# A change to a kernel

A Trainium2 kernel in raw Bass. Each change is traced through the code before it is run; then its result is given, and at the end why.

## The inputs

From the reference program:

~~~python
D_MODEL = 1024
BATCH = 1
SEQ = 512
DEPTH = 2
GRID_W = 64
CTX_LEN = 256
CHUNK = 64
EPS = 1e-6
N_MOD = 6
HY_WIDTH = D_MODEL // 4
HY_ORDER = 2
HY_SHORT = 3
HY_EMB = 33
HY_HIDDEN = 64
HY_FAST_DECAY = 0.3
HY_SLOW_DECAY = 1.5
HY_TARGET = 1e-2
GDN_HEADS = D_MODEL // 256
GDN_DK = 128
GDN_DV = 128
GDN_SHORT = 3
RET_HEADS = D_MODEL // 256
RET_DK = 64
RET_DV = 64
ROPE_BASE = 10000.0
MIX_WIDTH = HY_WIDTH + GDN_HEADS * GDN_DV + RET_HEADS * RET_DV
FFN_HIDDEN = ((8 * D_MODEL + 3 * 256 - 1) // (3 * 256)) * 256
IN_SIZES = (
    3 * HY_WIDTH,
    2 * GDN_HEADS * GDN_DK + GDN_HEADS * GDN_DV,
    GDN_HEADS * GDN_DV,
    2 * GDN_HEADS,
    2 * GDN_HEADS,
    RET_HEADS * RET_DK,
    RET_HEADS * RET_DK,
    RET_HEADS * RET_DV,
    RET_HEADS * RET_DV,
)
IN_WIDTH = sum(IN_SIZES)
kernel_name = 'hybrid_hyena_gdn_retention_dit'
~~~

The reference program's inputs, by name, type and shape:

~~~text
x: float32 [1, 512, 1024]
c: float32 [1, 1024]
ctx: float32 [1, 256, 1024]
c_ctx: float32 [1024]
mod_w: float32 [2, 1024, 6144]
mod_b: float32 [2, 6144]
norm1_g: float32 [2, 1024]
w_in: float32 [2, 1024, 3856]
hy_conv_w: float32 [2, 3, 768]
hy_conv_b: float32 [2, 768]
hy_f_w1: float32 [2, 33, 64]
hy_f_b1: float32 [2, 64]
hy_f_freq1: float32 [2, 64]
hy_f_w2: float32 [2, 64, 64]
hy_f_b2: float32 [2, 64]
hy_f_freq2: float32 [2, 64]
hy_f_w3: float32 [2, 64, 1024]
hy_bias: float32 [2, 2, 256]
gdn_conv_w: float32 [2, 3, 1536]
gdn_a_log: float32 [2, 2, 4]
gdn_dt_bias: float32 [2, 2, 4]
gdn_norm_g: float32 [2, 128]
ret_decay_logit: float32 [2, 2, 4]
w_out: float32 [2, 1024, 1024]
norm2_g: float32 [2, 1024]
ffn_w_in: float32 [2, 1024, 5632]
ffn_w_out: float32 [2, 2816, 1024]
final_norm_g: float32 [1024]
~~~

## The kernel

This version passes the check below. Parts that the changes do not touch are left out, as marked.

~~~python
import math
from contextlib import ExitStack
import numpy as np
import concourse.bass as bass
from concourse import mybir
F32 = mybir.dt.float32
BF16 = mybir.dt.bfloat16
F32R = mybir.dt.float32r
ALU = mybir.AluOpType
ACT = mybir.ActivationFunctionType
P = 128
D = 1024
DC = D // P
CTX = 256
LAT = 512
TOK = CTX + LAT
DEPTH = 2
FF = 2816
FC = FF // P
HYW = 256
HEADS = 4
# ... lines 22 to 24 left out
SEG = {"ctx": (0, CTX), "lat": (CTX, LAT)}
BLK = 2048
RING = 3
HY_COL, QKV_COL, Z_COL, AB_COL = 0, 768, 2304, 2816
RQ_COL, RK_COL, RV_COL, RG_COL = 2832, 3088, 3344, 3600
N_MODB, N_OUTB, N_FIB, N_FOB = 24, 4, FC, 2 * DC
IN_BLOCKS = [HY_COL, HY_COL + 256, HY_COL + 512, RQ_COL, RK_COL, RV_COL, RG_COL] \
    + [QKV_COL + 256 * i for i in range(6)] + [Z_COL, Z_COL + 256]
N_INB = len(IN_BLOCKS)
MODB, N1G, N2G, FNG = 0, 48, 56, 64
HCW, HCB, GCW, GNG = 72, 90, 96, 132
ALOG, DTB, RLOG, EPSC, EPSQ = 136, 144, 152, 160, 161
NPAR = 164
# ... lines 38 to 47 left out
WORK = 22528
# ... lines 49 to 51 left out
W_QKV, W_G, W_GRAW, W_GSQ = 0, 9216, 9216, 9216 + 3 * 772
# ... lines 53 to 57 left out
    def did(self, key=None):
        self.n += 1
        if key is not None:
            self.values[(self.name, key)] = self.n
        return self.sem, 1
    def at(self, *key):
        return self.sem, self.values.get((self.name, key[0] if len(key) == 1 else key), 1)
def backbone(nc, values, tokens, cond, weights, w_ab, layer_params, filter_params, mats, level_masks,
             tab_lat, tab_ctx, win_lat, win_ctx, zpos, ret_tab, rope_tab, out):
    with ExitStack() as stack:
# ... lines 68 to 72 left out
        ring = sb("ring", [P, RING, BLK])
# ... lines 74 to 76 left out
        hT = sb("hT", [P, DC, TOK])
        mix = sb("mix", [P, DC, TOK])
        work = sb("work", [P, WORK])
        def over(name, shape, at):
            return nc.alloc_sbuf_tensor_at(name, shape, F32R, offset=area + 4 * at)
        hid = [over("hid_hi", [P, FC, LAT], DC * 2 * LAT), over("hid_lo", [P, FC, LAT], DC * 2 * LAT + FC * LAT)]
        hmod = [over("hmod_hi", [P, DC, LAT], 0), over("hmod_lo", [P, DC, LAT], DC * LAT)]
# ... lines 84 to 90 stand in the diff
                    nc.alloc_sbuf_tensor_at("in_lo", [P, 2, DC * P], F32R, offset=tmp_at)]
        mat = sb("mat", [P, 8, P])
        lev = sb("lev", [P, 2, P + 64 * (NLEV - 1)], BF16)
        par = sb("par", [P, NPAR])
# ... lines 95 to 103 left out
        ps = stack.enter_context(nc.psum_tensor("ps", [P, 8, 512], F32))
# ... lines 105 to 108 left out
        def wk(at, *shape):
            n = int(np.prod(shape))
            v = work[:, at:at + n]
            if len(shape) == 2:
                return v.rearrange("p (a b) -> p a b", b=shape[1])
            if len(shape) == 3:
                return v.rearrange("p (a b c) -> p a b c", b=shape[1], c=shape[2])
            return v
        ident = mat[:, IDENT, :]
        ones = mat[:, ONES, :]
        eps = par[:, EPSC:EPSC + 1]
        epsq = par[:, EPSQ:EPSQ + 1]
        landed = [semaphore(f"weights_landed_{i}") for i in range(RING)]
# ... lines 122 to 129 left out
        S = {(e, p): Steps(semaphore(f"{e}_{p}_steps"), f"{e}_{p}", values) for e in engines for p in PARTS}
# ... lines 131 to 139 left out
        def stages():
            for l in range(DEPTH):
# ... lines 142 to 151 left out
                yield "gdn_proj", l
                yield "gdn", l
                yield "gdn_out", l
                yield "out", l
                for seg in (("lat", "ctx") if l == 0 else ("lat",)):
                    yield "norm2_" + seg, l
                    yield "ffn_in_" + seg, l
# ... lines 159 to 166 stand in the diff
        N_LAYER = N_MODB + N_INB + N_OUTB + N_FIB + N_FOB
        OFFSET = {"mod": 0, "in": N_MODB, "out": N_MODB + N_INB, "fi": N_MODB + N_INB + N_OUTB,
                  "fo": N_MODB + N_INB + N_OUTB + N_FIB}
        STREAM, POSITION = [], {}
        for l_ in range(DEPTH):
            for part, count in (("mod", N_MODB), ("in", N_INB), ("out", N_OUTB)):
                for i in range(count):
                    POSITION[l_, part, i] = len(STREAM)
                    STREAM.append(N_LAYER * l_ + OFFSET[part] + i)
            for s_ in (("lat", "ctx") if l_ == 0 else ("lat",)):
                for part, count in (("fi", N_FIB), ("fo", N_FOB)):
                    for i in range(count):
                        POSITION[l_, part + "_" + s_, i] = len(STREAM)
                        STREAM.append(N_LAYER * l_ + OFFSET[part] + i)
        def block_no(l, part, i):
            return POSITION[l, part, i]
        PIECES = [(n, m) for l_ in range(DEPTH)
                  for part, first, count in [("mod", 0, N_MODB), ("in", 7, N_INB), ("out", 0, N_OUTB)]
                  + [(p_ + "_" + s_, 0, c_)
                                                          for s_ in (("lat", "ctx") if l_ == 0 else ("lat",))
                                                          for p_, c_ in (("fi", N_FIB), ("fo", N_FOB))]
                  for n in (POSITION[l_, part, i] for i in range(first, count)) for m in range(2)]
        PIECE = {p_: q for q, p_ in enumerate(PIECES)}
        OF_MOD = {POSITION[l_, "mod", i] for l_ in range(DEPTH) for i in range(N_MODB)}
        OF_IN = {POSITION[l_, "in", i] for l_ in range(DEPTH) for i in range(7, N_INB)}
        OF_ROWS = {POSITION[l_, "fo_" + s_, i] for l_ in range(DEPTH)
                   for s_ in (("lat", "ctx") if l_ == 0 else ("lat",)) for i in range(N_FOB)}
        def piece(q):
# ... lines 195 to 201 stand in the diff
                raw = ring[:, n % RING, P * k0:P * k1].rearrange("p (k c) -> p k c", c=P)
            else:
                k0, k1 = 0, DC
                raw = ring[:, n % RING, :].rearrange("p (k c) -> p k c", k=DC)[:, :, P * m:P * m + P]
            parts = [w[:, q % 2, 0:P * (k1 - k0)].rearrange("p (k c) -> p k c", c=P)
                     for w in (in_parts if n in OF_IN else wpart)]
            return n, k0, k1 - k0, raw, parts
        def wait_block(eng, n):
            eng.wait_ge(landed[n % RING], 16 * (n // RING + 1))
        def segs(l, both=False):
            return ["lat", "ctx"] if (l == 0 or both) else ["lat"]
# ... lines 213 to 249 left out
        def ret_out(s, p):
            w = SEG[s][1]
            at = W_P if p else W_RM
            v = work[:, at:at + 4 * 512].rearrange("p (i t) -> p i t", i=4)
            return [v[:, i, 0:w] for i in range(4)]
        def units_of(l, c):
            at = sum(len(segs(l, both=(k >= 4))) for k in range(c))
            return list(enumerate(segs(l, both=(c >= 4)), at))
        def squares():
# ... lines 259 to 268 stand in the diff
            return 1 - n if n < 2 else CHUNKS + 1 - n
        def need_o(l, n):
            return l < DEPTH - 1 or n >= 2
        def flat(v):
# ... lines 273 to 283 left out
        oacc = hTf[:, 0:4 * TOK].rearrange("p (h t) -> p h t", t=TOK)
# ... lines 285 to 298 left out
        def _(sp):
# ... lines 300 to 302 left out
            for n, at in enumerate(STREAM):
                if n == 2 * RING:
                    sp.dma_start(xT[:, :, :], tokens).then_inc(tokens_in, 16)
                if n >= RING:
                    if (n - RING, 1) in PIECE:
                        sp.wait_ge(*S["vector", "proj"].at("lo", PIECE[n - RING, 1]))
                    else:
                        sp.wait_ge(*S["tensor", "proj"].at("block", n - RING))
                sp.dma_start(ring[:, n % RING, :], weights[at, :, :]).then_inc(landed[n % RING], 16)
            sp.wait_ge(*S["vector", "proj"].at("final", 7))
            sp.dma_start(out, hT[:, :, CTX:TOK]).then_inc(stored, 16)
            sp.wait_ge(stored, 16)
        @block.tensor
        def _(pe):
            T = S["tensor", "proj"]
            V = S["vector", "proj"]
            A = S["scalar", "proj"]
            def mod(l):
# ... lines 321 to 330 left out
                for b in range(N_MODB):
# ... lines 332 to 334 left out
                    for m in range(2):
                        q = PIECE[n, m]
                        k0, kc, parts = piece(q)[1], piece(q)[2], piece(q)[4]
# ... lines 338 to 344 left out
                        mm.then_inc(*T.did(("piece", q)))
# ... lines 346 to 353 left out
            def norm(name, l, sgs):
                for s in sgs:
                    t0, w = SEG[s]
                    for k in range(DC):
                        pe.wait_ge(*A.at(name, l, s, "sq", k))
                        sq = norm_area(name, s)[:, k, :]
# ... lines 360 to 376 stand in the diff
                    wait_block(pe, n)
                    for m in range(2):
                        ss = sgs_of(item)
                        for s in ss:
                            free = evac(item - 3, s) if item >= 3 and s in sgs_of(item - 3) else None
# ... lines 382 to 389 stand in the diff
                        lambda i, s: A.at("hy", l, i, s))
            def ret_proj(l):
                both = lambda i: segs(l, both=(i in (2, 3)))
                columns("ret", l, "in", (3, 4), both, hT, lambda i, s: A.at("ret", l, i, s))
                n = block_no(l, "in", 5)
                wait_block(pe, n)
                wv = ring[:, n % RING, :].rearrange("p (k c) -> p k c", c=256)
# ... lines 397 to 407 left out
                for m in range(2):
                    for s in segs(l):
                        item = 4 + m
                        free = A.at("ret", l, item - 3, s) if s in both(item - 3) else None
                        product("ret", l, item, m, n, s, hT, DC, free)
                T.values[(T.name, ("block", n))] = T.n
            def gdn_proj(l):
                def between(i):
                    if i == 1:
                        gate_sums(l)
                    if 3 <= i < 11:
                        head_norm(l, i - 3)
                both = lambda i: segs(l, both=(4 <= i < 12))
                for item in range(16):
                    q = PIECE[block_no(l, "in", 7 + item // 2), item % 2]
                    pe.wait_ge(*V.at("lo", q))
                    for s in both(item):
# ... lines 425 to 427 left out
                        split_product(q, ps[:, item % 3 + (0 if s == "lat" else 3), 0:w],
                                      lambda b, k: hpart[b][:, k, t0:t0 + w], 0,
                                      made=(lambda k: A.at("hT_hi", l, k), lambda k: V.at("hT_lo", l, k))
# ... lines 431 to 433 left out
            def split_product(q, out_, src, k_at, start=True, stop=True, made=None):
                n, k0, kc, raw, parts = piece(q)
                for i, (a, b) in enumerate(((1, 0), (0, 1), (0, 0))):
                    for k in range(kc):
                        if made is not None and i < 2:
                            pe.wait_ge(*made[b](k))
                        mm = pe.matmul(out_, parts[a][:, k, :], src(b, k_at + k), start=(start and i == 0 and k == 0),
                                       stop=(stop and i == 2 and k == kc - 1))
                return mm
            def out_proj(l):
                for item in range(DC):
                    q = PIECE[block_no(l, "out", item // 2), item % 2]
                    pe.wait_ge(*V.at("lo", q))
                    for s in segs(l):
# ... lines 448 to 450 left out
                        split_product(q, ps[:, item % 3 + (0 if s == "lat" else 3), 0:w],
                                      lambda b, k: mixp[b][:, k, t0:t0 + w], 0,
                                      made=(lambda k: A.at("mix_hi", l, k), lambda k: V.at("mix_lo", l, k))
# ... lines 454 to 456 left out
            def ffn_in(l, s):
                w = SEG[s][1]
                for item in range(2 * FC):
                    q = PIECE[block_no(l, "fi_" + s, item // 2), item % 2]
                    pe.wait_ge(*V.at("lo", q))
                    if item >= 6:
                        pe.wait_ge(*(V if item % 2 else A).at("fi", l, s, item - 6))
                    split_product(q, ps[:, item % 6, 0:w], lambda b, k: hmod[b][:, k, 0:w], 0,
                                  made=(lambda k: A.at("h_hi", l, s, k), lambda k: V.at("h_lo", l, s, k))
                                  if item == 0 else None)\
                        .then_inc(*T.did(("fi", l, s, item)))
                    T.values[(T.name, ("piece", q))] = T.n
            def ffn_out(l, s):
                w = SEG[s][1]
                for item in range(DC):
                    for part in range(4):
                        q = PIECE[block_no(l, "fo_" + s, 2 * item + part // 2), part % 2]
# ... lines 474 to 481 stand in the diff
            def filters(l, s):
                L = SEG[s][1]
                nt = L // P
                o = 0 if s == "lat" else 1536
# ... lines 486 to 507 left out
                pe.wait_ge(tables_in, tables_count(("mod" if s == "lat" else "filter_ctx"), l))
                pe.wait_ge(*VH.at(l, s, "bias"))
# ... lines 510 to 566 left out
            def retention(l):
# ... lines 568 to 609 left out
                for s in segs(l):
                    w = SEG[s][1]
                    for p in range(2):
                        oc, cc, sq, rs = ret_out(s, p)
# ... lines 614 to 617 left out
                    for p in range(2):
                        oc, cc, sq, rs = ret_out(s, p)
# ... lines 620 to 623 left out
            TG, VG, AG, GG = (S[e, "gdn"] for e in engines)
# ... lines 625 to 648 left out
            def gdn(l):
# ... lines 650 to 697 left out
                for n in range(CHUNKS + 1):
                    m = n - 1
                    for d in range(2):
                        if m >= 1:
# ... lines 702 to 707 left out
                            four(bank(d, 0), lambda h: G[d]["kbg"][:, h, :], lambda h: G[d]["Y"][:, h, :])\
                                .then_inc(*TG.did((l, m, d, "wT")))
                    for d in range(2):
                        if n < CHUNKS:
# ... lines 712 to 714 left out
                            turned(bank(d, 3), lambda h: G[d]["L"][:, h, :]).then_inc(*TG.did((l, n, d, "LT")))
                    if m >= 0:
                        for d in range(2):
# ... lines 718 to 725 left out
                            mm.then_inc(*TG.did((l, m, d, "vn")))
                        for d in range(2):
# ... lines 728 to 731 left out
                            if need_o(l, m):
# ... lines 733 to 737 left out
                                mm.then_inc(*TG.did((l, m, d, "o")))
                            four(bank(d, 3), lambda h: g["kg"][:, h, :], lambda h: g["vn"][:, h, :])\
                                .then_inc(*TG.did((l, m, d, "upd")))
                    if n == CHUNKS:
                        break
                    for d in range(2):
# ... lines 744 to 746 left out
                        turned(bank(d, 0), lambda h: qkv[:, 4 + h, cs]).then_inc(*TG.did((l, n, d, "k")))
# ... lines 748 to 750 left out
                    between = {1: (v_turned, 0), 2: (gates, 0), 3: (attn_turned, 0), 4: (decay, 1), 5: (gram, 1), 6: (scores, 1)}
                    for i in range(1, NLEV):
                        part, ahead = between.get(i, (None, 0))
                        for d in range(2):
# ... lines 755 to 760 left out
                            mm.then_inc(*TG.did((l, n, d, "P", i)))
                        if part and n + ahead < CHUNKS:
                            part(n + ahead, 0)
                        for d in range(2):
# ... lines 765 to 769 left out
                            for h in range(HEADS):
                                mm = pe.matmul(bank(d, 2)[:, 64 * h:64 * h + 64], g["Y"][:, h, :],
                                               g["P"][:, 64 * h:64 * h + 64], start=True, stop=True)
                            mm.then_inc(*TG.did((l, n, d, "XP", i)))
                        if part and n + ahead < CHUNKS:
                            part(n + ahead, 1)
# ... lines 776 to 791 stand in the diff
                elif stage == "norm1":
                    norm("norm1", l, ["lat", "ctx"])
                elif stage == "filter_ctx":
                    for _ in filters(l, "ctx"):
                        pass
                elif stage == "hy_proj":
# ... lines 798 to 822 left out
        def _(act):
            T, V, A, G = (S[e, "proj"] for e in engines)
            TH, VH, AH, GH = (S[e, "hyena"] for e in engines)
            TR, VR, AR, GR = (S[e, "ret"] for e in engines)
            TG, VG, AG, GG = (S[e, "gdn"] for e in engines)
# ... lines 828 to 831 left out
            def norm(name, l, sgs):
# ... lines 833 to 840 left out
                for s in sgs:
                    t0, w = SEG[s]
                    act.wait_ge(*T.at(name, l, s))
                    act.activation(rstd[:, t0:t0 + w], ps[:, 0 if s == "lat" else 1, 0:w], ACT.Sqrt,
                                   bias=eps, scale=1.0 / D).then_inc(*A.did((name, l, s, "sqrt")))
# ... lines 846 to 848 left out
                for s in sgs:
                    t0, w = SEG[s]
                    e = 0 if s == "lat" else 1
                    for k in range(DC):
# ... lines 853 to 858 left out
                        else:
                            act.activation(h, h, ACT.Identity, bias=shift).then_inc(*A.did((name, l, s, "h", k)))
# ... lines 861 to 869 left out
            def hy_proj(l):
# ... lines 871 to 884 left out
            def gdn_proj(l):
                qkv = wk(W_QKV, 12, TOK)
                act.wait_ge(*G.at("halo", l, "gd"))
                def silu(i):
                    act.wait_ge(*V.at("gd", l, i, "conv"))
                    ss = segs(l, both=(i >= 4))
                    lo = min(SEG[s][0] for s in ss)
                    act.activation(qkv[:, i, lo:TOK], qkv[:, i, lo:TOK], ACT.Silu).then_inc(*AG.did(("gds", l, i)))
                q0 = PIECE[block_no(l, "in", 7), 0]
# ... lines 894 to 911 left out
                for i in range(12, 16):
                    if i < 15:
                        split_hi(q0 + i + 1)
                    for s in segs(l):
                        t0, w = SEG[s]
                        act.wait_ge(*T.at("gd", l, i, s))
                        act.activation(mix[:, 2 + i - 12, t0:t0 + w], ps[:, i % 3 + (0 if s == "lat" else 3), 0:w],
                                       ACT.Silu).then_inc(*A.did(("gd", l, i, s)))
                    if i == 12:
                        silu(11)
# ... lines 922 to 933 stand in the diff
            def out_proj(l):
                q0 = PIECE[block_no(l, "out", 0), 0]
                split_hi(q0)
                for k in range(2, 6):
# ... lines 938 to 943 left out
                        square("norm2", l, "lat", item - 2)
                act.wait_ge(*V.at("out", l, DC - 1, "lat"))
                square("norm2", l, "lat", DC - 1)
            def ffn_in(l, s):
# ... lines 948 to 954 stand in the diff
                        if i >= 2:
                            act.wait_ge(*V.at("fi", l, s, item - 3))
                        act.activation(tmp[:, i % 2, 0:w], ps[:, item % 6, 0:w], ACT.Silu)\
                            .then_inc(*A.did(("fi", l, s, item)))
                    else:
                        act.wait_ge(*V.at("fi", l, s, item))
                        act.activation(hid[0][:, i, 0:w], tmp[:, 2 + i % 2, 0:w], ACT.Copy)\
# ... lines 962 to 978 stand in the diff
                    act.activation(modrow[:, b % 2, :], ps[0:4, b % 2, 0:256], ACT.Copy)\
                        .then_inc(*A.did(("modrow", l, b)))
                    if b in FILTERS_ACT:
                        next(filt)
                for _ in filt:
                    pass
            def filters(l, s):
# ... lines 986 to 994 left out
                for j in range(nt):
                    kj = K[:, j, :].rearrange("p (n c) -> p n c", n=2)
                    for i in range(2):
                        act.wait_ge(*TH.at(l, s, "K", i, j))
                        src = ps[:, 5 if i else 6, :].rearrange("p (n c) -> p n c", n=2)
                        if i == 0:
                            act.activation(kj[:, :, 0:256], src, ACT.Copy).then_inc(*AH.did())
                            act.activation(kj[:, :, 512:768], src, ACT.Copy).then_inc(*AH.did((l, s, "K", i, j)))
                        else:
                            act.activation(kj[:, :, 256:512], src, ACT.Copy).then_inc(*AH.did((l, s, "K", i, j)))
# ... lines 1005 to 1016 left out
            def retention(l):
# ... lines 1018 to 1029 left out
                for s in segs(l):
                    w = SEG[s][1]
                    for p in range(2):
                        oc, cc, sq, rs = ret_out(s, p)
                        last = list(ret_work(l))[-1]
# ... lines 1035 to 1041 left out
                    for p in range(2):
                        oc, cc, sq, rs = ret_out(s, p)
                        act.wait_ge(*VR.at(l, s, p, "cc"))
                        act.activation(sq, cc, ACT.Square).then_inc(*AR.did((l, s, p, "sq")))
                    for p in range(2):
                        oc, cc, sq, rs = ret_out(s, p)
                        act.wait_ge(*TR.at(l, s, p, "var"))
                        act.activation(rs, ps[:, 2 + p, 0:w], ACT.Sqrt, bias=eps).then_inc(*AR.did((l, s, p, "sqrt")))
            def gates_a(l):
                act.wait_ge(*VG.at(l, "negabs"))
                act.activation(gs[:, 2, :, :], gs[:, 2, :, :], ACT.Exp).then_inc(*AG.did((l, "e")))
                act.activation(gs[:, 9, 0, :], par[:, ALOG:ALOG + 8], ACT.Exp).then_inc(*AG.did((l, "ea")))
                act.activation(gs[:, 5, :, :], gs[:, 5, :, :], ACT.Exp, scale=-1.0).then_inc(*AG.did((l, "eb")))
                act.wait_ge(*VG.at(l, "u"))
                act.activation(gs[:, 4, :, :], gs[:, 3, :, :], ACT.Ln).then_inc(*AG.did((l, "lnu")))
            def gates_b(l):
                act.wait_ge(*TG.at(l, "gc"))
# ... lines 1059 to 1063 left out
            def head_squares(l, c):
                qkv = wk(W_QKV, 12, TOK)
                act.wait_ge(*AG.at("gds", l, c))
                for u, s in units_of(l, c):
                    t0, w = SEG[s]
                    if u >= 2:
                        act.wait_ge(*TG.at(l, "nrm", u - 2))
                    act.activation(squares()[:, u % 2, 0:w], qkv[:, c, t0:t0 + w], ACT.Square)\
                        .then_inc(*AG.did((l, "nsq", u)))
            def head_roots(l, c):
                for u, s in units_of(l, c):
                    w = SEG[s][1]
                    act.wait_ge(*TG.at(l, "nrm", u))
                    if u >= 2:
                        act.wait_ge(*GG.at(l, "nmul", u - 2))
                    act.activation(roots()[:, u % 2, 0:w], ps[:, 6 + u % 2, 0:w], ACT.Sqrt,
                                   bias=epsq if c < 4 else eps, scale=float(P) if c < 4 else 1.0)\
                        .then_inc(*AG.did((l, "sqrt", u)))
            def gdn(l):
                G_ = [group(d) for d in range(2)]
                def moved(to, n, d, b, step, key, func=ACT.Copy, scale=1.0):
                    act.wait_ge(*TG.at(l, n, d, *step))
# ... lines 1086 to 1089 left out
                for n in range(CHUNKS + 1):
# ... lines 1091 to 1102 left out
                    for i in range(NLEV):
# ... lines 1104 to 1108 left out
                            if need_o(l, n) and i == 3:
                                moved("attnT", n, d, 0, ("attnT",), ("attnT",))
                            if i == 4 and n + 1 < CHUNKS:
                                moved("dec", n + 1, d, 0, ("dec",), ("dec",), ACT.Exp)
# ... lines 1113 to 1135 stand in the diff
                        act.wait_ge(start_in, 48)
                        act.activation(condT[:, :, :], condT[:, :, :], ACT.Silu).then_inc(*A.did("silu_c"))
                        act.activation(cond_parts[:, 4 * DC:4 * DC + P], ones, ACT.Copy).then_inc(*A.did())
                        act.wait_ge(*A.at("silu_c"))
                        act.activation(cond_rows[:, :, 0, :], condT[:, :, :], ACT.Copy).then_inc(*A.did("cond_hi"))
                    mod(l)
# ... lines 1142 to 1172 left out
        def _(dve):
            T, V, A, G = (S[e, "proj"] for e in engines)
            TH, VH, AH, GH = (S[e, "hyena"] for e in engines)
            TR, VR, AR, GR = (S[e, "ret"] for e in engines)
            TG, VG, AG, GG = (S[e, "gdn"] for e in engines)
            def step(ins, steps, key=None):
                ins.then_inc(*steps.did(key))
                dve.wait_ge(steps.sem, steps.n)
            def mod(l):
# ... lines 1182 to 1194 left out
                dve.wait_ge(*T.at("turned", l, N_MODB - 1))
# ... lines 1196 to 1240 left out
            def hy_proj(l):
# ... lines 1242 to 1291 left out
            def head_scale(l, c):
                for u, s in units_of(l, c):
                    w = SEG[s][1]
                    dve.wait_ge(*AG.at(l, "sqrt", u))
                    rs = roots()[:, u % 2, 0:w]
                    dve.reciprocal(rs, rs).then_inc(*VG.did((l, "nrec", u)))
            def gdn_proj(l):
                qkv = wk(W_QKV, 12, TOK)
                q0 = PIECE[block_no(l, "in", 7), 0]
# ... lines 1301 to 1323 left out
            def split_lo(q):
                n, k0, kc, raw, parts = piece(q)
                dve.wait_ge(*A.at("hi", q))
                dve.tensor_tensor(parts[1], raw, parts[0].bitcast(F32), ALU.subtract).then_inc(*V.did(("lo", q)))
            def out_proj(l):
                q0 = PIECE[block_no(l, "out", 0), 0]
                split_lo(q0)
                for k in range(DC):
                    lo = 0 if l == 0 else CTX
# ... lines 1333 to 1336 left out
                for i in range(DC):
                    if i < DC - 1:
                        split_lo(q0 + i + 1)
                    for s in segs(l):
                        dve.wait_ge(*T.at("out", l, i, s))
                        residual(("out", l, i, s), i, s, 16, i % 3 + (0 if s == "lat" else 3))
            def ffn_in(l, s):
# ... lines 1344 to 1351 stand in the diff
                        dve.wait_ge(*T.at("fi", l, s, item))
                        dve.wait_ge(*A.at("fi", l, s, item - 1))
                        step(dve.tensor_tensor(h, ps[:, item % 6, 0:w], tmp[:, i % 2, 0:w], ALU.mult), V,
                             ("fi", l, s, item))
                        dve.wait_ge(*A.at("hid_hi", l, s, i))
                        dve.tensor_tensor(hid[1][:, i, 0:w], h, hid[0][:, i, 0:w].bitcast(F32), ALU.subtract)\
# ... lines 1358 to 1364 stand in the diff
                            split_lo(q0 + 4 * i + part + 1)
                    dve.wait_ge(*T.at("fo", l, s, i, 3))
                    residual(("fo", l, s, i), i, s, 40, i % 6)
            def filters(l, s):
# ... lines 1369 to 1388 left out
                dve.wait_ge(tables_in, tables_count(("mod" if s == "lat" else "filter_ctx"), l))
# ... lines 1390 to 1403 left out
                for i in range(2):
                    ins = dve.tensor_tensor(sd[0:1, i, 0, :], sd[0:1, i, 0, :], fp[0:1, FBIAS:FBIAS + 512], ALU.add)
                    ins.then_inc(*VH.did((l, s, "bias") if i == 1 else None))
# ... lines 1407 to 1432 left out
            def retention(l):
# ... lines 1434 to 1457 left out
                for s, h, chunks in work_list:
# ... lines 1459 to 1467 left out
                    for i, c in enumerate(chunks):
# ... lines 1469 to 1476 left out
                        src = dt if s == "lat" else ctx_decay(h)
# ... lines 1478 to 1480 left out
                for s in segs(l):
                    t0, w = SEG[s]
                    for p in range(2):
                        oc, cc, sq, rs = ret_out(s, p)
                        dve.wait_ge(*TR.at(l, s, p, "mu"))
                        dve.tensor_tensor(cc, oc, ps[:, p, 0:w], ALU.subtract).then_inc(*VR.did((l, s, p, "cc")))
                    for p in range(2):
                        oc, cc, sq, rs = ret_out(s, p)
# ... lines 1489 to 1493 left out
            def gdn(l):
# ... lines 1495 to 1511 left out
                def queries(n, d):
                    g, c = G_[d], chunk_of(n, d)
                    if need_o(l, n) and n > 0:
                        dve.wait_ge(*TG.at(l, n, d, "egc"))
                        dve.tensor_tensor(g["qgT"], wk(W_QKV, 12, TOK)[:, 0:HEADS, P * c:P * c + P], bank(d, 0),
                                          ALU.mult).then_inc(*VG.did((l, n, d, "qgT")))
                def state(n, d):
                    g, c = G_[d], chunk_of(n, d)
                    dve.wait_ge(*TG.at(l, n, d, "upd"))
                    if n == 0:
                        dve.tensor_copy(g["S"], bank(d, 3)).then_inc(*VG.did((l, n, d, "S")))
                    else:
                        dve.wait_ge(*GG.at(l, n, d, "Sgl"))
                        dve.tensor_tensor(g["S"], g["Sgl"], bank(d, 3), ALU.add).then_inc(*VG.did((l, n, d, "S")))
                def output(n, d):
                    c = chunk_of(n, d)
                    if need_o(l, n):
                        dve.wait_ge(*TG.at(l, n, d, "o"))
# ... lines 1530 to 1539 left out
                for n in range(CHUNKS):
                    for d in range(2):
                        g = G_[d]
                        if n > 0:
                            dve.wait_ge(*TG.at(l, n - 1, d, "YT", NLEV - 1))
# ... lines 1545 to 1556 left out
                    for i in range(1, NLEV):
                        for d in range(2):
                            g = G_[d]
                            dve.wait_ge(*TG.at(l, n, d, "P", i))
                            mask = lev[:, d, P + 64 * (i - 1):P + 64 * i].rearrange("p (n b) -> p n b", b=1 << i)\
                                .unsqueeze(1).broadcast_to([P, HEADS, 64 >> i, 1 << i])
                            dve.tensor_tensor(packed(g["P"], i), joined(bank(d, 1), d, i), mask, ALU.mult)\
                                .then_inc(*VG.did((l, n, d, "P", i)))
                        for d in range(2):
                            g = G_[d]
                            dve.wait_ge(*TG.at(l, n, d, "XP", i))
# ... lines 1568 to 1573 left out
                            elif i == 5 and n + 1 < CHUNKS:
                                l_matrix(n + 1, d)
                            elif i == 6 and n + 1 < CHUNKS:
                                attention(n + 1, d)
                for d in range(2):
# ... lines 1579 to 1596 stand in the diff
                elif stage == "norm1":
                    norm("norm1", l, ["lat", "ctx"])
                elif stage == "filter_ctx":
                    for _ in filters(l, "ctx"):
                        pass
                elif stage == "hy_proj":
# ... lines 1603 to 1627 left out
        def _(pool):
            T, V, A, G = (S[e, "proj"] for e in engines)
            TH, VH, AH, GH = (S[e, "hyena"] for e in engines)
            TR, VR, AR, GR = (S[e, "ret"] for e in engines)
            TG, VG, AG, GG = (S[e, "gdn"] for e in engines)
# ... lines 1633 to 1790 left out
        lo, hi = math.log(1e-2) / 1.5, math.log(1e-2) / 0.3
        w = np.exp(-t[:, None] * np.abs(np.linspace(lo, hi, HYW))[None, :])
        w = w.reshape(L // P, P, HYW)
        first = w[0:1].copy()
        first[0, 0] = 0
# ... lines 1796 to 1798 left out
    for L, at in ((LAT, 0), (CTX, LAT)):
# ... lines 1800 to 1826 left out
    blocks = []
# ... lines 1828 to 1897 left out
~~~

## The check

Each version is built for the chip and then run in the instruction-level simulator with its race detector on. The run must end, and the outputs must be finite and agree with the reference within bounds. A version can fail by a data race, a semaphore race, a deadlock, NaN or inf, wrong values, a read of memory that it has not written, or a refusal by the build. The simulator fills memory that was never written with NaN and refuses most reads of bytes that still belong to an earlier tile.

## Change 1, to the kernel above

~~~diff
--- before.py
+++ after.py
@@ -84,7 +84,8 @@
         mixp = [over("mix_hi", [P, DC, TOK], 2 * DC * TOK), over("mix_lo", [P, DC, TOK], 3 * DC * TOK)]
         w_at = DC * 2 * LAT + 2 * FC * LAT
         wpart = [over("w_hi", [P, 2, DC * P], w_at), over("w_lo", [P, 2, DC * P], w_at + 2 * DC * P)]
-        mod_parts = [over("mod_hi", [P, 2, BLK // 2], 1024), over("mod_lo", [P, 2, BLK // 2], 1024 + BLK)]
+        mod_parts = [[over(f"mod_{part}_{i}", [P, BLK // 2], BLK // 2 * at) for i, at in enumerate(places)]
+                     for part, places in (("hi", (1, 2, 3)), ("lo", (4, 5, 11)))]
         part_at = 2 * DC * TOK + W_HPART
         hpart = [over("h_hi", [P, DC, TOK], part_at), over("h_lo", [P, DC, TOK], 0)]
         in_parts = [over("in_hi", [P, 2, DC * P], part_at + DC * TOK),
@@ -159,8 +160,8 @@
                     yield "ffn_out_" + seg, l
             yield "final", DEPTH - 1
         ORDER = list(stages())
-        def chained(stage):
-            return stage.startswith("ffn_in")
+        def chained(e, stage):
+            return stage.startswith("ffn_in") or e == "tensor" and (stage.startswith("ffn_out") or stage == "hy_proj")
         def before(stage):
             i = ORDER.index(stage)
             return ORDER[i - 1] if i else None
@@ -195,7 +196,7 @@
             n, m = PIECES[q]
             if n in OF_MOD:
                 cut = [v.rearrange("p (k c) -> p k c", c=256) for v in
-                       [ring[:, n % RING, BLK // 2 * m:BLK // 2 * (m + 1)]] + [w[:, q % 2, :] for w in mod_parts]]
+                       [ring[:, n % RING, BLK // 2 * m:BLK // 2 * (m + 1)]] + [w[q % 3][:, :] for w in mod_parts]]
                 return n, 4 * m, 4, cut[0], cut[1:]
             if n in OF_ROWS:
                 k0, k1 = ((0, 6), (6, 11))[m]
@@ -259,10 +260,13 @@
             return wk(W_GSQ, 2, 512)
         def roots():
             return wk(W_GSQ + 1024, 2, 512)
-        def out_units(l):
-            for h in range(HEADS):
-                for s in segs(l):
-                    yield h, s
+        def head_squares_of():
+            return {"lat": wk(W_G, HEADS, LAT), "ctx": wk(W_G + HEADS * LAT, HEADS, CTX)}
+        def head_roots_of():
+            at = W_G + HEADS * TOK
+            return {"lat": work[:, at:at + LAT], "ctx": work[:, at + LAT:at + TOK]}
+        def norm_place(s, h):
+            return ps[:, 2 + h, 0:LAT] if s == "lat" else ps[:, 6 + h // 2, CTX * (h % 2):CTX * (h % 2) + CTX]
         def chunk_of(n, d):
             if d == 0:
                 return n
@@ -360,17 +364,19 @@
                         mm = pe.matmul(ps[:, 0 if s == "lat" else 1, 0:w], ones, sq,
                                        start=(k == 0), stop=(k == DC - 1))
                     mm.then_inc(*T.did((name, l, s)))
-            def product(name, l, item, m, n, s, src, kc, free, cols=None):
+            def product(name, l, item, m, n, s, src, kc, free):
                 t0, w = SEG[s]
                 bank = item % 3 + (0 if s == "lat" else 3)
                 if free is not None:
                     pe.wait_ge(*free)
                 wv = ring[:, n % RING, :].rearrange("p (k c) -> p k c", c=256)
                 for k in range(kc):
+                    if item == 0:
+                        pe.wait_ge(*A.at("norm1", l, s, "h", k))
                     mm = pe.matmul(ps[:, bank, 0:w], wv[:, k, P * m:P * m + P], src[:, k, t0:t0 + w],
                                    start=(k == 0), stop=(k == kc - 1))
                 mm.then_inc(*T.did((name, l, item, s)))
-            def columns(name, l, part, blocks, sgs_of, src, evac, kc=DC, between=None):
+            def columns(name, l, part, blocks, sgs_of, src, evac, kc=DC):
                 item = 0
                 for b in blocks:
                     n = block_no(l, part, b)
@@ -382,8 +388,6 @@
                             product(name, l, item, m, n, s, src, kc, free)
                         if m == 1:
                             T.values[(T.name, ("block", n))] = T.n
-                        if between is not None:
-                            between(item)
                         item += 1
             def hy_proj(l):
                 columns("hy", l, "in", range(0, 3), lambda i: segs(l), hT,
@@ -474,8 +478,13 @@
                         pe.wait_ge(*V.at("lo", q))
                         if part == 0 and item >= 6:
                             pe.wait_ge(*V.at("fo", l, s, item - 6))
-                        split_product(q, ps[:, item % 6, 0:w], lambda b, k: hid[b][:, k, 0:w],
-                                      11 * (part // 2) + piece(q)[1], start=(part == 0), stop=(part == 3))\
+                        if part == 0 and item == 0:
+                            pe.wait_ge(*A.at("fi", l, s, 2 * FC - 2))
+                        at = 11 * (part // 2) + piece(q)[1]
+                        split_product(q, ps[:, item % 6, 0:w], lambda b, k: hid[b][:, k, 0:w], at,
+                                      start=(part == 0), stop=(part == 3),
+                                      made=(lambda k: A.at("hid_hi", l, s, at + k),
+                                            lambda k: V.at("hid_lo", l, s, at + k)) if item == 0 else None)\
                             .then_inc(*T.did(("fo", l, s, item, part)))
                         T.values[(T.name, ("piece", q))] = T.n
             TH, VH, AH, GH = (S[e, "hyena"] for e in engines)
@@ -776,16 +785,21 @@
                         for d in range(2):
                             x_turned(n, d, i)
             def gdn_out(l):
-                osq = wk(W_G, 2, 512)
-                for u, (h, s) in enumerate(out_units(l)):
+                osq, rs = head_squares_of(), head_roots_of()
+                for s in segs(l):
                     w = SEG[s][1]
-                    if u >= 2:
-                        pe.wait_ge(*AG.at(l, "osqrt", u - 2))
-                    pe.wait_ge(*AG.at(l, "osq", u))
-                    pe.matmul(ps[:, u % 2, 0:w], ones, osq[:, u % 2, 0:w], start=True, stop=True)\
-                        .then_inc(*TG.did((l, "onrm", u)))
+                    for h in range(HEADS):
+                        pe.wait_ge(*AG.at(l, "osq", s, h))
+                        mm = pe.matmul(ps[32 * h:32 * h + 32, 0 if s == "lat" else 1, 0:w], ones[:, 0:32],
+                                       osq[s][:, h, :], start=True, stop=True)
+                    mm.then_inc(*TG.did((l, "onrm", s)))
+                for s in segs(l):
+                    pe.wait_ge(*VG.at(l, "orec", s))
+                    for h in range(HEADS):
+                        pe.matmul(norm_place(s, h), ones[32 * h:32 * h + 1, :], rs[s][32 * h:32 * h + 1, :],
+                                  start=True, stop=True).then_inc(*TG.did((l, "ospread", s, h)))
             for stage, l in ORDER:
-                if before((stage, l)) and not chained(stage):
+                if before((stage, l)) and not chained("tensor", stage):
                     fence(pe, before((stage, l)))
                 if stage == "mod":
                     mod(l)
@@ -922,12 +936,10 @@
             def split_hi(q):
                 n, k0, kc, raw, parts = piece(q)
                 wait_block(act, n)
-                if q >= 2:
-                    act.wait_ge(*T.at("piece", q - 2))
+                depth = 3 if n in OF_MOD else 2
+                if q >= depth:
+                    act.wait_ge(*T.at("piece", q - depth))
                 act.activation(parts[0], raw, ACT.Copy).then_inc(*A.did(("hi", q)))
-            def next_piece(q, last):
-                if q < last:
-                    split_hi(q + 1)
             def mix_hi(l, k):
                 lo = 0 if l == 0 else CTX
                 act.activation(mixp[0][:, k, lo:TOK], mix[:, k, lo:TOK], ACT.Copy).then_inc(*A.did(("mix_hi", l, k)))
@@ -948,7 +960,7 @@
                 w = SEG[s][1]
                 q0 = PIECE[block_no(l, "fi_" + s, 0), 0]
                 for item in range(2 * FC):
-                    next_piece(q0 + item, q0 + 2 * FC - 1)
+                    split_hi(q0 + item + 1)
                     i = item // 2
                     if item % 2 == 0:
                         act.wait_ge(*T.at("fi", l, s, item))
@@ -962,17 +974,17 @@
                             .then_inc(*A.did(("hid_hi", l, s, i)))
             def ffn_out(l, s):
                 q0 = PIECE[block_no(l, "fo_" + s, 0), 0]
-                for q in range(q0, q0 + 2 * N_FOB):
+                for q in range(q0 + 1, q0 + 2 * N_FOB):
                     split_hi(q)
             def mod(l):
                 filt = filters(l, "lat")
                 q0 = PIECE[block_no(l, "mod", 0), 0]
-                split_hi(q0)
-                split_hi(q0 + 1)
+                for q in range(3):
+                    split_hi(q0 + q)
                 for b in range(N_MODB):
-                    if b + 1 < N_MODB:
-                        split_hi(q0 + 2 * b + 2)
-                        split_hi(q0 + 2 * b + 3)
+                    for q in (2 * b + 3, 2 * b + 4):
+                        if q < 2 * N_MODB:
+                            split_hi(q0 + q)
                     act.wait_ge(*T.at("block", block_no(l, "mod", b)))
                     if b >= 2:
                         act.wait_ge(*T.at("turned", l, b - 2))
@@ -1113,23 +1125,21 @@
                         for d in range(2):
                             moved("Y", n, d, 3, ("YT", i), ("Y", i))
             def gdn_out(l):
-                osq, rs = wk(W_G, 2, 512), wk(W_G + 1024, 2, 512)
-                units = list(out_units(l))
+                osq, rs = head_squares_of(), head_roots_of()
+                for s in segs(l):
+                    t0, w = SEG[s]
+                    for h in range(HEADS):
+                        act.activation(osq[s][:, h, :], oacc[:, h, t0:t0 + w], ACT.Square)\
+                            .then_inc(*AG.did((l, "osq", s, h)))
+                for s in segs(l):
+                    w = SEG[s][1]
+                    act.wait_ge(*TG.at(l, "onrm", s))
+                    act.activation(rs[s], ps[:, 0 if s == "lat" else 1, 0:w], ACT.Sqrt, bias=eps, scale=1.0 / P)\
+                        .then_inc(*AG.did((l, "osqrt", s)))
                 for k in (0, 1, 6, 7):
                     mix_hi(l, k)
-                for u, (h, s) in enumerate(units):
-                    t0, w = SEG[s]
-                    if u >= 2:
-                        act.wait_ge(*TG.at(l, "onrm", u - 2))
-                    act.activation(osq[:, u % 2, 0:w], oacc[:, h, t0:t0 + w], ACT.Square)\
-                        .then_inc(*AG.did((l, "osq", u)))
-                    act.wait_ge(*TG.at(l, "onrm", u))
-                    if u >= 2:
-                        act.wait_ge(*VG.at(l, "omul", u - 2))
-                    act.activation(rs[:, u % 2, 0:w], ps[:, u % 2, 0:w], ACT.Sqrt, bias=eps, scale=1.0 / P)\
-                        .then_inc(*AG.did((l, "osqrt", u)))
             for stage, l in ORDER:
-                if before((stage, l)) and not chained(stage):
+                if before((stage, l)) and not chained("scalar", stage):
                     fence(act, before((stage, l)))
                 if stage == "mod":
                     if l == 0:
@@ -1344,8 +1354,7 @@
                 w = SEG[s][1]
                 q0 = PIECE[block_no(l, "fi_" + s, 0), 0]
                 for item in range(2 * FC):
-                    if item < 2 * FC - 1:
-                        split_lo(q0 + item + 1)
+                    split_lo(q0 + item + 1)
                     if item % 2:
                         i = item // 2
                         h = tmp[:, 2 + i % 2, 0:w]
@@ -1358,7 +1367,6 @@
                             .then_inc(*V.did(("hid_lo", l, s, i)))
             def ffn_out(l, s):
                 q0 = PIECE[block_no(l, "fo_" + s, 0), 0]
-                split_lo(q0)
                 for i in range(DC):
                     for part in range(4):
                         if 4 * i + part < 2 * N_FOB - 1:
@@ -1579,18 +1587,20 @@
                     state(CHUNKS - 1, d)
                     output(CHUNKS - 1, d)
             def gdn_out(l):
-                rs = wk(W_G + 1024, 2, 512)
-                for u, (h, s) in enumerate(out_units(l)):
+                rs = head_roots_of()
+                for s in segs(l):
+                    dve.wait_ge(*AG.at(l, "osqrt", s))
+                    step(dve.reciprocal(rs[s], rs[s]), VG, (l, "orec", s))
+                for s in segs(l):
                     t0, w = SEG[s]
-                    dve.wait_ge(*AG.at(l, "osqrt", u))
-                    step(dve.reciprocal(rs[:, u % 2, 0:w], rs[:, u % 2, 0:w]), VG)
-                    o = oacc[:, h, t0:t0 + w]
-                    step(dve.scalar_tensor_tensor(o, o, par[:, GNG:GNG + 1], rs[:, u % 2, 0:w], ALU.mult, ALU.mult),
-                         VG, (l, "omul", u))
-                    z = mix[:, 2 + h, t0:t0 + w]
-                    step(dve.tensor_tensor(z, z, o, ALU.mult), VG)
+                    for h in range(HEADS):
+                        dve.wait_ge(*TG.at(l, "ospread", s, h if s == "lat" else h | 1))
+                        o = oacc[:, h, t0:t0 + w]
+                        step(dve.scalar_tensor_tensor(o, o, par[:, GNG:GNG + 1], norm_place(s, h), ALU.mult, ALU.mult), VG)
+                        z = mix[:, 2 + h, t0:t0 + w]
+                        step(dve.tensor_tensor(z, z, o, ALU.mult), VG)
             for stage, l in ORDER:
-                if before((stage, l)) and not chained(stage):
+                if before((stage, l)) and not chained("vector", stage):
                     fence(dve, before((stage, l)))
                 if stage == "mod":
                     mod(l)
~~~

### Trace

1. Hunks in order.
- `mod_parts`: three separate hi and three lo tensors at `area` words 1024·(1,2,3) and 1024·(4,5,11).
- `chained(e, stage)`: the tensor queue drops its fence before `ffn_out_*` and `hy_proj`.
- `piece`: mod slots become `q % 3`.
- `out_units` removed; `head_squares_of`, `head_roots_of`, `norm_place` added (work words from W_G, banks 2 to 7).
- `product`: waits on norm1 "h" at item 0; `columns` loses `between`.
- PE `ffn_out`: a wait on `fi` 42 and `made` waits at item 0.
- PE/ACT/DVE `gdn_out`: 32-column norms in banks 0 and 1, then one-row broadcasts.
- ACT `split_hi`: depth 3 for mod; the ffn split runs one piece past `ffn_in`; mod prefetch reordered.
- DVE: matching `split_lo` moves.

2. Mod addresses. `hT` is 8·768 = 6144 words, `mix` is 6144, and `mixp` at 12288 fits `work`, so `area` starts at `hT`. Places 1 to 5 are words 1024 to 6143 in `hT`; place 11 is 11264 to 12287, the end of `mix`. Slots do not overlap each other. Do `cond_parts` or the lat filter use place 5 or 11? Their addresses are left out. The gap at places 6 to 10 (5120 words) can hold the visible 4·8+128 words of `cond_parts`, but this is not proof.

3. Mod slot reuse. Pieces 0, 1, 2 fill slots 0, 1, 2. At b=0 ACT splits 3 and 4, waiting on T pieces 0 and 1; at b=10, 23 and 24 wait on 20 and 21; at b=22 only 47 is split; at b=23 none. All 48 are made once. DVE's `split_lo(q)` waits on `hi` q, so the lo slot is protected by the same wait. Could the extra lookahead deadlock? Piece 2b+4 is block b+2, whose load waits on lo of block b-1, which is older. Before `modrow` b, ACT now has made hi up to 2b+4, a superset of the earlier 2b+3. No cycle appears in the printed waits. In layer 1, first waits name fo pieces q-3, already issued.

4. ffn_in's extra piece. There are 44 fi pieces and the fo pieces follow directly in `PIECES`, so `q0 + 43 + 1` is fo piece 0. It goes to `wpart` slot q%2, words 30720 to 34815 of `area`, beyond `hid` (8192 to 30719). `split_hi` waits on T piece q-2, fi item 42. The ring load waits on lo of fi block 19, long done. ACT then makes fo pieces 1 to 31; DVE makes 1 to 31 through `4 * i + part + 1`. Each is made once, so this closes.

5. PE entering `ffn_out` unfenced. Bank 0 was last used by fi item 42, read by ACT; `A.at("fi", l, s, 2 * FC - 2)` covers it. Bank 1 was used by item 43, read by DVE. Is ffn_out item 1 ordered after that? Item 0's four parts cover k 0..5, 6..10, 11..16, 17..21, and its `made` waits reach `hid_lo` 21, which DVE increments after fi 43. Banks 2 to 5 are older. Pass i=0 waits on hid_hi, i=1 on hid_lo, and i=2 rereads hi. The lambda over `at` is called at once. Closed.

6. PE entering `hy_proj` unfenced. Item 0 reads `hT[:, k]` after ACT's "h" increment for that segment and k; later items follow in order. Banks 0 and 1 were read by ACT's Sqrt for norm1, and both Sqrts precede the first "h" in ACT's stream, strict FIFO by the Trainium skill's tensor engine page. The first wait therefore closes those banks. `columns("ret", ...)` also starts at item 0 and repeats satisfied waits.

7. Could `filter_ctx` stand directly before `hy_proj`? Then ACT's read of bank 5 for the last `K` could meet hy item 2 in ctx, also bank 5. The stage order lies in lines left out. `tables_count` names "mod" and "filter_ctx" as loads, which would suit a ctx filter after the lat convolution, but the dispatch order has it beside norm1. This remains open.

8. gdn_out memory. Squares take work words 9216 to 12287, roots 12288 to 13055. ACT's `mix_hi` for 0, 1, 6, 7 writes only within work 0 to 6143. `mix_lo` (6144 to 12287) comes in `out_proj`, behind a fence. `oacc` is `hT` 0 to 3071. No overlap.

9. gdn_out operands. `raw` is subtracted from without a bitcast while the `over` tensors need `.bitcast(F32)`, so the default tiles, `ones` and the roots among them, appear to be F32; the broadcast is then not reduced by the F32R format. First matmul: K=128, M=32 into partitions 32h..32h+31 of bank 0 or 1, a column tile. All 128 partitions are filled before Sqrt reads them, because `onrm` follows head 3. The broadcast takes row 32h of `ones` and `rs`, K=1, M=128. The tensor engine page allows starts at 0/32/64/96. The result is head h's reciprocal on every partition, which is the same value as before.

10. PSUM in gdn_out. Lat uses banks 2 to 5. Ctx heads 0 and 1 share bank 6, heads 2 and 3 bank 7. DVE waits on `h | 1`, so it does not read a bank that PE still writes. The second `start=True` clears bits, not data, and nothing accumulates. However, heads 0 and 1 come from row tiles 0 and 32, and the PSUM page warns that different row tiles may not write one bank × quadrant at once. Nothing printed separates them. The same engine pages also say matmuls start and complete in program order, yet row tiles run concurrently; on silicon this is a hazard. Whether the race detector models it between two instructions of one queue is not shown.

11. gdn_out waits. ACT: squares, then Sqrt after `onrm`; DVE: both reciprocals, each after `osqrt`; PE: spreads after `orec`; DVE multiplies after `ospread`. Keys match on both sides. There is no cycle. The vector instruction has one PSUM tensor input, which is legal.

12. Removed names. Printed calls to `columns` carry no `between`. The Pool stage loop is left out, so whether it calls `chained` cannot be checked.

13. Weighing: no certain fault was found. The hazards, in order, are the unprinted position of `filter_ctx`, unprinted users of mod place 11, and row tiles sharing banks 6 and 7. The riskiest new access whose close is printed is PE's unfenced write of banks 0 and 1 in `ffn_out`, closed by the `fi` 42 wait and the `hid_lo` waits. The forecast is a pass, with a data race as the main alternative.

Verdict before the run: it passes the check (chance of passing: 70 in 100).

### Result

The version failed with a data race.

~~~text
PsumBankConflict: PSUM bank conflict (core 0): PE WRITE(ps) and the earlier PE WRITE(ps) both use PSUM bank 6, partitions 0-31, and nothing orders them: the earlier instruction is PE instruction #3365 and engine PE is only synchronized with PE instructions through #3360. PSUM collision: two Tensor Engine matmuls from different row tiles (stationary operands at SBUF partitions 0 and 32, tiling mode 32x128) write the same PSUM bank quadrant (partitions 0-127 and 0-127) without ordering. The PE array runs different row tiles of one tiling mode concurrently; on trn2 this is NRT error 1004 (PSUM_COLLISION) at 4 or more fp32 columns per matmul and silently wrong sums at 1-2 columns.
Prior Instruction I-4848 :  PE Matmult wait:S[vector_gdn_steps]>=293 out=[dt.float32@ps_set+3072:[[4096, 128], [1, 256]]] in=[dt.float32@work_set+12800:[[22528, 1], [1, 256]], dt.float32@mat_set+128:[[1024, 1], [1, 128]]] start_tensor_calc=True stop_tensor_calc=True tile_size=(32, 128) tile_position=(0, 0)  update:S[tensor_gdn_steps]++1
Current Instruction I-4849 :  PE Matmult out=[dt.float32@ps_set+3328:[[4096, 128], [1, 256]]] in=[dt.float32@work_set+733696:[[22528, 1], [1, 256]], dt.float32@mat_set+32896:[[1024, 1], [1, 128]]] start_tensor_calc=True stop_tensor_calc=True tile_size=(32, 128) tile_position=(32, 0)  update:S[tensor_gdn_steps]++1
~~~

## Trying a fix

Step 10 found this fault: PE #3365 (`I-4848`, row tile 0) and `I-4849` (row tile 32) are ctx heads 0 and 1 of `ospread` in bank 6. Heads 2 and 3 repeat it in bank 7. A completion wait before each odd ctx head supplies the missing order.

~~~diff
--- before.py
+++ after.py
@@ -797,4 +797,6 @@
                     pe.wait_ge(*VG.at(l, "orec", s))
                     for h in range(HEADS):
+                        if s == "ctx" and h % 2:
+                            pe.wait_ge(*TG.at(l, "ospread", s, h - 1))
                         pe.matmul(norm_place(s, h), ones[32 * h:32 * h + 1, :], rs[s][32 * h:32 * h + 1, :],
                                   start=True, stop=True).then_inc(*TG.did((l, "ospread", s, h)))
~~~

Each odd ctx head now waits for the even head's own completion increment, so both pairs in banks 6 and 7 are ordered. The lat heads have a bank each. Two waits are added, both in layer 0, on increments already issued by PE, so no cycle arises. Remaining risk lies in later code the first run may not have reached: the unfenced `ffn_out` and layer 1's mod slots and `hy_proj`. A pass is likely. Chance of passing: 84 in 100.

The patched version passed the check.

The pass confirms that the added waits order both ctx pairs and that the first run hid no later fault that the check can find; the patched version was not run on a chip. The patch cures the fault. It gives up the overlap of the two row tiles in each pair and, in PE's queue order, holds head 2 behind head 0. In `norm_place`, ctx heads 1 and 3 could instead use banks 0 and 1, free after the ctx `orec`; that variant was not run.

## Why change 1 failed

The deciding rule is in the Trainium skill's PSUM page: different row tiles may not write one PSUM bank at the same time, software must order them, and disjoint columns do not help. That page measures a hardware error at four or more fp32 columns, and these matmuls have 256. Before the change, `gdn_out` issued only matmuls over all 128 rows of `ones`, so no two of them came from different row tiles.

The trace in hindsight. Step 10 had the fault and let it go: "Whether the race detector models it between two instructions of one queue is not shown." The check in the statement already counts a data race, and the step itself noted that nothing printed separates the writes, so the hazard for a chip was found in full; only whether the detector reports it was open. Completion in program order, which it set against this, does not stop two row tiles from writing at once.

Step 13 then ranked this conflict below two doubts about unprinted lines and forecast a pass; "no certain fault was found" is false.

The other doubts named, the position of `filter_ctx` and the users of place 11, are not touched by the patch, and the patched version passed the check.

To carry over. When a change issues matmuls with K under 128 from different row tiles, list the bank and the 32-partition quadrants of each output: two row tiles of one tiling mode must not write one bank in the same quadrant, whatever columns they write, unless a wait or an explicit drain makes the earlier matmul complete before the later one. Different banks are safe.
